# A change to a kernel

A Trainium2 kernel in raw Bass. Each change is traced through the code before it is run; then its result is given, and at the end why.

## The inputs

From the reference program:

~~~python
D_MODEL = 1024
BATCH = 1
SEQ = 256
DEPTH = 1
DEC_BATCH = 1
DEC_SEQ = 64
PAST_LEN = 512
CHUNK = 64
D_MIX = D_MODEL
GLA_HEADS = 4
GLA_WIDTH = D_MIX // 2
GLA_DV = GLA_WIDTH // GLA_HEADS
GLA_DK = GLA_DV // 2
GLA_KW = GLA_HEADS * GLA_DK
GATE_RANK = 16
GATE_TAU = 16.0
POOL_WIDTH = D_MIX - GLA_WIDTH
POOL_GROUPS = 4
POOL_GC = POOL_WIDTH // POOL_GROUPS
POOL_WINDOWS = (2, 4, 8, 16)
POOL_BUF = max(POOL_WINDOWS) - 1
SPLITS = (GLA_KW, 2 * GLA_KW, 2 * GLA_KW + GLA_WIDTH, 2 * GLA_KW + 2 * GLA_WIDTH,
          2 * GLA_KW + 2 * GLA_WIDTH + GATE_RANK)
D_IN = 2 * GLA_KW + 2 * GLA_WIDTH + GATE_RANK + POOL_WIDTH
N_MEM = 256
MEM_HEADS = 4
MEM_HD = D_MODEL // MEM_HEADS
N_EXPERTS = 32
TOP_K = 4
D_FF = D_MODEL
SWIGLU_ALPHA = 1.702
SWIGLU_LIMIT = 7.0
MOE_BLOCK = 128
EPS = 1e-6
kernel_name = "hymba_gla_pool_memxattn_moe_stream_step"
_drawn_inputs = setup_inputs
def setup_inputs(seed: int = 0) -> dict:
    key = jax.random.key(seed)
    ks = iter(jax.random.split(key, 40))
    f32 = jnp.float32
    def nrm(shape, s):
        return jax.random.normal(next(ks), shape, f32) * s
    def gain(n):
        return 1.0 + 0.05 * jax.random.normal(next(ks), (DEPTH, n), f32)
    return {
        "x_prompt": nrm((BATCH, SEQ, D_MODEL), 1.0),
        "x_sample": nrm((DEC_BATCH, DEC_SEQ, D_MODEL), 1.0),
        "mem_prompt": nrm((BATCH, N_MEM, D_MODEL), 1.0),
        "state_gla": nrm((DEPTH, DEC_BATCH, GLA_HEADS, GLA_DK, GLA_DV), 0.5),
        "state_pool": nrm((DEPTH, DEC_BATCH, POOL_BUF, POOL_WIDTH), 1.0),
        "cache_mem_k": nrm((DEPTH, DEC_BATCH, N_MEM, MEM_HEADS, MEM_HD), 1.0),
        "cache_mem_v": nrm((DEPTH, DEC_BATCH, N_MEM, MEM_HEADS, MEM_HD), 1.0),
        "norm_mix": gain(D_MODEL),
        "w_in": nrm((DEPTH, D_MODEL, D_IN), D_MODEL ** -0.5),
        "w_gate": nrm((DEPTH, GATE_RANK, GLA_KW), GATE_RANK ** -0.5),
        "b_gate": nrm((DEPTH, GLA_KW), 0.1),
        "gla_gain": gain(GLA_WIDTH),
        "pool_w": nrm((DEPTH, POOL_GROUPS, POOL_GC, POOL_GC), POOL_GC ** -0.5),
        "pool_scale": gain(POOL_WIDTH),
        "w_out": nrm((DEPTH, D_MIX, D_MODEL), D_MIX ** -0.5),
        "norm_mem_q": gain(D_MODEL),
        "norm_mem_kv": gain(D_MODEL),
        "w_mq": nrm((DEPTH, D_MODEL, D_MODEL), D_MODEL ** -0.5),
        "w_mk": nrm((DEPTH, D_MODEL, D_MODEL), D_MODEL ** -0.5),
        "w_mv": nrm((DEPTH, D_MODEL, D_MODEL), D_MODEL ** -0.5),
        "w_mo": nrm((DEPTH, D_MODEL, D_MODEL), D_MODEL ** -0.5),
        "norm_moe": gain(D_MODEL),
        "w_router": nrm((DEPTH, D_MODEL, N_EXPERTS), D_MODEL ** -0.5),
        "b_router": nrm((DEPTH, N_EXPERTS), 0.01),
        "w_up": nrm((DEPTH, N_EXPERTS, D_MODEL, 2 * D_FF), D_MODEL ** -0.5),
        "b_up": nrm((DEPTH, N_EXPERTS, 2 * D_FF), 0.01),
        "w_down": nrm((DEPTH, N_EXPERTS, D_FF, D_MODEL), D_FF ** -0.5),
        "b_down": nrm((DEPTH, N_EXPERTS, D_MODEL), 0.01),
        "norm_final": gain(D_MODEL)[0],
    }
def setup_inputs(seed=0):
    import zlib
    import numpy as np
    out = dict(_drawn_inputs(seed))
    spreads = {}
    factors = {'norm_mem_q': 2.783, 'b_up': 8.0, 'b_down': 8.0}
    for name, (base, spread) in spreads.items():
        noise = np.random.default_rng([zlib.crc32(name.encode()), seed]).standard_normal(out[name].shape)
        drawn = base * np.exp(spread * noise) if base else spread * noise
        out[name] = __import__('jax').numpy.asarray(drawn.astype(out[name].dtype))
    for name, factor in factors.items():
        out[name] = (out[name] * factor).astype(out[name].dtype)
    return out
~~~

## The kernel

This version passes the check below. Parts that the changes do not touch are left out, as marked.

~~~python
from contextlib import ExitStack, contextmanager
import concourse.bass as bass
from concourse import mybir
F32 = mybir.dt.float32
F32R = mybir.dt.float32r
I32 = mybir.dt.int32
ALU = mybir.AluOpType
ACT = mybir.ActivationFunctionType
AX = mybir.AxisListType
P = 128
D = 1024
KT = D // P
LP, LS = 256, 64
NT = LP + LS
TILES = [(0, 128), (128, 128), (256, 64)]
HEADS, DK, DV = 4, 64, 128
KW, GW = HEADS * DK, HEADS * DV
# ... lines 18 to 20 left out
POOL = 512
BUF = 15
UP_P, UP_S = BUF + LP, BUF + LS
UPAD = UP_P + UP_S
NMEM, AH, AHD = 256, 4, 256
E = 32
# ... lines 27 to 32 left out
COL = dict(q=0, k=KW, v=2 * KW, g=2 * KW + GW, r=2 * KW + 2 * GW, u=2 * KW + 2 * GW + RANK)
class Jobs:
    def __init__(self, table):
        self.job, self.order, count = {}, [], {"A": 0, "D": 0}
        for n, (name, last) in enumerate(table):
            count[last] += 1
            self.job[name] = (n, last, count[last])
            self.order.append((last, count[last]))
    def bank(self, name):
        return self.job[name][0] % 8
    def filled_at(self, name):
        return self.job[name][0] + 1
# ... lines 45 to 49 left out
def job_table():
# ... lines 51 to 53 left out
    t += [(f"KTp{i}", "A") for i in range(4)]
# ... lines 55 to 64 left out
    t += [("o0", "D"), ("o1", "D")]
    t += [(f"oT{i}", "D") for i in range(4)]
    t += [(f"out{i}", "D") for i in range(KT)]
    t += [(f"mq{i}", "D") for i in range(KT)] + [("rms1", "D")]
    t += [(f"s{i}", "A") for i in SCORES]
    t += [("PT4", "D"), ("PT0", "D"), ("PT1", "D"), ("PV4", "A"), ("PV0", "D"), ("PT2", "D"), ("PT3", "D"), ("PV1", "D")]
    t += [("aoT", "D"), ("PV2", "D"), ("PV3", "D")]
    t += [("mo0", "D"), ("mo1", "D")]
    for i in range(2, 7):
        t += [(f"mo{i}", "D"), (f"x2_{i - 2}", "A")]
    t += [("mo7", "D"), ("rpart", "A"), ("x2_5", "A"), ("x2_6", "A"), ("router", "D"), ("x2_7", "A")]
    t += [("rank", "D")]
    return t
def build(nc, a, o):
    J = Jobs(job_table())
    with ExitStack() as ctx:
        sems = {}
        def S(name):
            if name not in sems:
                sems[name] = ctx.enter_context(nc.semaphore(name))
            return sems[name]
# ... lines 86 to 97 left out
        def reg(at, n):
            return place(at, n, 0)
        def parts(at, n, k=KT):
            return place(at, n, 1).rearrange("p (k f) -> p k f", k=k)
        RA, RB0, RB1, RD, RP = 0, 16384, 24576, 32768, 40960
        upA = reg(RA, 16384).rearrange("p (k f) -> p k f", k=KT)
        upB = reg(RB0, 16384).rearrange("p (k f) -> p k f", k=KT)
        wdn = reg(RD, 8192).rearrange("p (k f) -> p k f", k=KT)
        wlast = reg(RA + 8192, 8192).rearrange("p (k f) -> p k f", k=KT)
        c = RP
        def take(n):
            nonlocal c
            r = reg(c, n); c += n
            return r
        ident, iota = take(128), take(128)
        OH_at = c
        tri, ones, below = take(128), take(128), take(128)
        bupT = take(E * 16).rearrange("p (e f) -> p e f", e=E)
        GT_at = c
        wr = take(KT * E).rearrange("p (k e) -> p k e", k=KT)
        gwr = take(KT * E).rearrange("p (k e) -> p k e", k=KT)
        vec = take(40)
        small = take(152)
        brout = take(E)
        g_mix, g_memq, g_memkv, g_moe = (vec[:, 8 * i:8 * i + 8] for i in range(4))
        g_gla, pscale = vec[:, 32:36], vec[:, 36:40]
        XT_at = c; xT = take(2560).rearrange("p (k t) -> p k t", k=KT)
        GX_at = c; take(2560)
        CAT_at = c; catT = take(2560).rearrange("p (k t) -> p k t", k=KT)
        SP_at = c
        upad = take(4 * UPAD).rearrange("p (g t) -> p g t", g=4)
        rstdb = take(NT)
        rT = take(NT)
        wgate = take(KW)
        wr_col = take(KT * 32).rearrange("p (k c) -> p k c", k=KT)
# ... lines 133 to 147 left out
        ms1, rs1, rs1p, rs1n = (small[:, 132 + 3 * i:135 + 3 * i] for i in range(4))
        xtok = reg(RB1, 3072).rearrange("p (i d) -> p i d", i=3)
        mem = reg(GX_at, 2048).rearrange("p (i d) -> p i d", i=2)
        memT = reg(RB1 + 5120, 2048).rearrange("p (k m) -> p k m", k=KT)
        memH, memL = parts(RB1 + 3072, 2048), parts(RB1 + 5120, 2048)
        mem0 = rstdb[:, 0:256]
        wmkH, wmkL = parts(RA, 8192), parts(RB0, 8192)
        wmvH, wmvL = parts(RA + 8192, 8192), parts(RD, 8192)
        qkH, qkL = parts(RD, 4096), parts(RA, 4096)
        vH, vL = parts(RD + 4096, 4096), parts(RA + 4096, 4096)
        gH, gL = parts(RD + 4096, 4096), parts(RA + 8192, 4096)
        uH, uL = parts(RD, 4096), parts(RA + 12288, 4096)
# ... lines 160 to 172 stand in the diff
        kT = reg(RB0 + 7552, 640).rearrange("p (r t) -> p r t", r=2)
        w_qk = reg(RA, 4096).rearrange("p (k f) -> p k f", k=KT)
        w_v = reg(RA + 4096, 4096).rearrange("p (k f) -> p k f", k=KT)
        w_g = reg(RA + 8192, 4096).rearrange("p (k f) -> p k f", k=KT)
        w_u = reg(RA + 12288, 4096).rearrange("p (k f) -> p k f", k=KT)
        la0 = reg(CAT_at, 768).rearrange("p (i f) -> p i f", i=3)
        la1 = reg(CAT_at + 768, 768).rearrange("p (i f) -> p i f", i=3)
        at = RA
        def takeA(n):
            nonlocal at
            r = reg(at, n); at += n
            return r
        bT = takeA(640).rearrange("p (r t) -> p r t", r=2)
        eb = takeA(640).rearrange("p (r t) -> p r t", r=2)
        enb = takeA(640).rearrange("p (r t) -> p r t", r=2)
        ebl = takeA(640).rearrange("p (r t) -> p r t", r=2)
        kdT = takeA(640).rearrange("p (r t) -> p r t", r=2)
        qdz = takeA(1280).rearrange("p (h t) -> p h t", h=4)
        klz = takeA(1280).rearrange("p (c f) -> p c f", c=5)
        AT = takeA(1536).rearrange("p (i h t) -> p i h t", i=3, h=4)
# ... lines 193 to 223 stand in the diff
        U = reg(XT_at, 1024)
        XG = U[:, 0:512]
        sg = U[:, 0:512].rearrange("p (k s) -> p k s", k=KT)
        glu = U[:, 512:1024].rearrange("p (k s) -> p k s", k=KT)
        lin = reg(XT_at + 1024, 512).rearrange("p (k s) -> p k s", k=KT)
        XTe = reg(XT_at + 1536, 512).rearrange("p (q h s) -> p q h s", q=4, h=2)
        lin_last = reg(XT_at + 1536, 512).rearrange("p (k s) -> p k s", k=KT)
        YH_at = XT_at + 2048
        YH = [place(YH_at, 512, 1), place(x_at, 512, 1)]
        Y, YL = reg(x_at + 512, 1024), place(x_at + 512, 1024, 1)
        OH = reg(OH_at, 384).rearrange("p (i s) -> p i s", i=3)
        GT = place(GT_at, NT, 1)
# ... lines 236 to 247 left out
        nfinal = reg(RB0, D)
        wide2 = reg(RB0 + D, 3 * D).rearrange("p (i d) -> p i d", i=3)
        gate_stack, bias_stack = YH[0][0:96, 0:NT], YL[0:96, :]
        filled, freed = S("bank_filled"), {"A": S("bank_read_by_act"), "D": S("bank_read_by_dve")}
        def took(eng, name):
            eng.wait_ge(filled, J.filled_at(name))
        def has(eng, name):
            last, n = J.freed_at(name)
            eng.wait_ge(freed[last], n)
# ... lines 257 to 263 left out
        def high(act, part, whole):
            return act.activation(part, whole, ACT.Copy)
        def low(dve, part, whole, upper):
            return dve.tensor_tensor(part, whole, upper.bitcast(F32), ALU.subtract)
        def product3(pe, out, lhs, rhs, start, stop):
            (lh, ll), (rh, rl) = lhs, rhs
            for n, (l_, r_) in enumerate(((lh, rl), (ll, rh), (lh, rh))):
                ins = pe.matmul(out, l_, r_, start=start and n == 0, stop=stop and n == 2)
            return ins
# ... lines 273 to 276 left out
        def bank(name, n=512, rows=P):
            return ps[0:rows, J.bank(name), 0:n]
# ... lines 279 to 306 left out
        def moe_sync(sp):
# ... lines 308 to 345 left out
            sp.wait_ge(S("v_out"), 16)
            sp.wait_ge(S("states_out"), 32)
            sp.wait_ge(S("hist_out"), 32)
# ... lines 349 to 378 left out
        def down_product(pe, w, k0, nk, rows=lin, at_bank=6):
            for k in range(k0, k0 + nk):
                for n_ in range(2):
                    ins = pe.matmul(ps[64 * n_:64 * n_ + 64, at_bank, :], rows[:, k, :],
# ... lines 383 to 512 left out
        def moe_act(act):
# ... lines 514 to 533 left out
            def one(e, h, pair, first, last):
# ... lines 535 to 552 left out
                if not first:
# ... lines 554 to 559 left out
                    behind = isinstance(e, int) and e >= E - 2
                    if not behind:
# ... lines 562 to 564 left out
                    if not behind:
# ... lines 566 to 602 left out
        def moe_dve(dve):
# ... lines 604 to 710 left out
            with overflowing(dve), dve.Fori(0, E) as e:
                for b in range(1, NBLK):
# ... lines 713 to 721 left out
                    if h == 1:
                        for i, (t0, rows) in enumerate(TILES):
                            dve.wait_ge(S("combine"), pair * 3 + 3 + i + 1)
                            dve.tensor_tensor(acc[0:rows, i, :], ps[0:rows, 4 - 2 * i:6 - 2 * i, :].rearrange("p b f -> p (b f)"),
                                              acc[0:rows, i, :], ALU.add).then_inc(S("combined"), 1)
# ... lines 727 to 743 left out
        def _(sp):
            def load(dst, src, name):
                sp.dma_start(dst, src).then_inc(S(name), 16)
            load(memT[:, 0:2, :], a["memT"][:, 0:2, :], "memT_in0")
            for k in range(4):
                load(wmk[:, k, :], a["w_mk"][:, k, :], f"wmk_in{k}")
                if k == 0:
                    load(memT[:, 2:8, :], a["memT"][:, 2:8, :], "memT_in1")
            for i in (2, 3):
                load(wmk[:, 2 * i:2 * i + 2, :], a["w_mk"][:, 2 * i:2 * i + 2, :], f"wmk_in{i + 2}")
            def load_wmv(i):
                load(wmv[:, 2 * i:2 * i + 2, :], a["w_mv"][:, 2 * i:2 * i + 2, :], f"wmv_in{i}")
            load_wmv(0)
            load_wmv(1)
            load(mem[:, :, :], a["mem_prompt"][0].rearrange("(i p) d -> p i d", p=P), "mem_in")
            load_wmv(2)
            load_wmv(3)
            load(xT[:, :, :], a["xT"], "xT_in")
            load(xtok[:, 0:2, :], a["x_prompt"][0].rearrange("(i p) d -> p i d", p=P), "x_in")
            load(xtok[0:LS, 2, :], a["x_sample"][0], "x_in")
            load(bupT, a["bupT"], "bup_in")
            sp.wait_ge(filled, J.filled_at("K3"))
            load(w_qk, a["w_qk"], "wqk_in")
            load(w_v, a["w_v"], "wv_in")
            sp.wait_ge(filled, J.filled_at("V3"))
            load(w_u, a["w_u"], "wu_in")
# ... lines 770 to 806 stand in the diff
            pool.memset(ident[:, :], 0.0).then_inc(S("const0"), 1)
            pool.memset(tri[:, :], 1.0 / 16.0).then_inc(S("const0"), 1)
            pool.memset(ones[:, :], 1.0).then_inc(S("const0"), 1)
            pool.memset(below[:, :], 1.0).then_inc(S("const0"), 1)
            pool.memset(small[:, :], 1.0).then_inc(S("const0"), 1)
            pool.wait_ge(S("const0"), 1)
            pool.affine_select(out=ident[:, :], in_=ident[:, :], compare_op=ALU.not_equal, fill=1.0, base=0,
                               pattern=[[-1, P]], channel_multiplier=1).then_inc(S("const1"), 1)
            pool.wait_ge(S("const0"), 5)
            pool.dma_start(wr_col, a["w_r"]).then_inc(S("gate_in"), 16)
            pool.dma_start(wgate[0:97, :], a["gate3"]).then_inc(S("gate_in"), 16)
            pool.affine_select(out=tri[:, :], in_=tri[:, :], compare_op=ALU.is_ge, fill=0.0, base=0,
                               pattern=[[1, P]], channel_multiplier=-1).then_inc(S("const2"), 1)
# ... lines 820 to 825 left out
            pool.memset(upad[:, :, 0:BUF], 0.0)
            pool.dma_start(wr, a["w_router"][0].rearrange("(k p) e -> p k e", p=P)).then_inc(S("router_in"), 16)
            pool.dma_start(brout, a["b_router"].broadcast_to([P, E])).then_inc(S("router_in"), 16)
            pool.dma_start(prev, a["prevT"]).then_inc(S("prev_in"), 16)
# ... lines 830 to 832 left out
            pool.dma_start(o["mem_v"][0, 0].rearrange("(i p) h d -> p i (h d)", p=P), Vp[:, :, :]).then_inc(S("v_out"), 16)
            pool.dma_start(Sbuf[4], a["state_gla"][0, 0].rearrange("(r h) d e -> (h d) r e", r=2)).then_inc(S("s0_in"), 16)
# ... lines 835 to 867 left out
            for g in range(4):
                sg_ = (s_a, s_b)[g % 2]
                for t0, n0, u0 in ((0, LP, BUF), (LP, LS, UP_P + BUF)):
# ... lines 871 to 878 left out
            pool.dma_start(o["gla_p"][0, 0].rearrange("(r h) d e -> (h d) r e", r=2), Sbuf[3]).then_inc(S("states_out"), 16)
            pool.dma_start(o["gla_s"][0, 0].rearrange("(r h) d e -> (h d) r e", r=2), Sbuf[5]).then_inc(S("states_out"), 16)
            pool.wait_ge(S("hist_copied"), 2)
            for i, name in enumerate(("pool_p", "pool_s")):
                pool.dma_start(o[name], hist[:, i]).then_inc(S("hist_out"), 16)
            has(pool, "router")
            pool.wait_ge(S("states_out"), 32)
# ... lines 886 to 896 left out
        def _(act):
            def free(ins, name):
                assert J.freed_at(name) == ("A", free.n + 1), name
# ... lines 900 to 906 left out
            def high_memory(w, wH, what, chunks):
                for i in chunks:
                    act.wait_ge(S(f"w{what}_in{i}"), 16)
                    high(act, wH[:, 2 * i:2 * i + 2, :], w[:, 2 * i:2 * i + 2, :]).then_inc(S(f"w{what}H"), 1)
            act.wait_ge(S("memT_in0"), 16)
            high_mem(1)
            for k in range(1, 4):
                act.wait_ge(S(f"wmk_in{k}"), 16)
                high(act, wmkH[:, k, :], wmk[:, k, :]).then_inc(S("wmkH"), 1)
# ... lines 916 to 918 left out
            for i in (2, 3):
                act.wait_ge(S(f"wmk_in{i + 2}"), 16)
                high(act, wmkH[:, 2 * i:2 * i + 2, :], wmk[:, 2 * i:2 * i + 2, :]).then_inc(S("wmkH"), 1)
# ... lines 922 to 935 left out
            for k in range(KT):
                act.activation(gxH[:, k, :], xT[:, k, :], ACT.Copy, scale=g_mix[:, k:k + 1]).then_inc(S("gx"), 1)
# ... lines 938 to 946 left out
            for i in range(4):
                took(act, f"K{i}")
# ... lines 949 to 952 left out
            for i in range(4):
                took(act, f"V{i}")
                free(act.activation(Vp[:, i // 2, 512 * (i % 2):512 * (i % 2) + 512], bank(f"V{i}"), ACT.Copy,
                                    scale=rsm[:, i // 2:i // 2 + 1]), f"V{i}")
            def high_in(name):
                for j, n in enumerate(split_at[name]):
                    _, w, wH, _, rows, cols = split[n - 1]
                    if name == "u":
                        took(act, ("q0", "q1", "k0", "k1")[j])
                    high(act, wH[:, rows, cols], w[:, rows, cols]).then_inc(S("w_inH"), 1)
            took(act, "V3")
            act.wait_ge(S("wqk_in"), 16)
            high_in("qk")
            for i in range(4):
                took(act, f"KTp{i}")
                free(act.activation(KTp[:, 2 * i:2 * i + 2, :].rearrange("p k m -> p (k m)"), bank(f"KTp{i}"),
                                    ACT.Copy), f"KTp{i}")
            act.wait_ge(S("wv_in"), 16)
            high_in("v")
            for j, (i0, ni, n) in enumerate(((0, 2, P), (2, 1, 64))):
                took(act, f"gate{j}")
# ... lines 974 to 984 left out
            for i, (t0, n) in enumerate(TILES):
                took(act, f"v{i}")
# ... lines 987 to 996 left out
            act.activation(upad[:, :, UP_P:UP_P + BUF], prev, ACT.Copy).then_inc(S("prev_copied"), 1)
            act.wait_ge(S("gla_zero"), 2)
            for c_ in range(5):
                i, r0 = c_ // 2, 64 * (c_ % 2)
                j = 0 if i < 2 else 1
                if c_ in (0, 4):
                    took(act, f"klT{j}")
                b = ps[r0:r0 + 64, J.bank(f"klT{j}"), 256 * (i % 2):256 * (i % 2) + 256]
                ins = act.activation(klz[r0:r0 + 64, c_, :], b, ACT.Copy)
                if c_ in (3, 4):
                    free(ins, f"klT{j}")
            has(act, "g3")
            act.activation(sgT_e, sgT_f, ACT.Sigmoid).then_inc(S("g_sigmoid"), 1)
            act.activation(small[:, 145:146], small[:, 146:147], ACT.Sqrt)
            for i in O_ORDER:
                n = TILES[i][1]
                has(act, f"o{i}")
                act.activation(osq[0:n, i, :], otok[0:n, i, :], ACT.Square).then_inc(S("o_sq"), 1)
            act.wait_ge(S("meansq"), 2)
# ... lines 1016 to 1025 stand in the diff
                has(act, name)
                high(act, catH[:, k, :], catT[:, k, :]).then_inc(S("catH"), 1)
            for i, t_end in enumerate((UP_P, UPAD)):
                act.activation(hist[:, i], upad[:, :, t_end - BUF:t_end], ACT.Copy).then_inc(S("hist_copied"), 1)
            for g in range(4):
                high_cat(4 + g, f"pool{g}")
            high_square(2)
            high_square(3)
            for h in range(4):
                high_cat(h, f"oT{h}")
            for k in range(KT):
                has(act, f"out{k}")
                act.activation(gxH[:, k, :], xT[:, k, :], ACT.Copy, scale=g_memq[:, k:k + 1]).then_inc(S("gx1"), 1)
# ... lines 1039 to 1045 left out
            for m, j in enumerate(SCORES):
                took(act, f"s{j}")
                act.wait_ge(S("score_max"), 2 * m + 2)
                for h2 in range(2):
                    dst = probs_s[:, h2, :] if j == SAMPLE else probs_p[:, j // 2, 2 * (j % 2) + h2, :]
# ... lines 1051 to 1056 left out
            took(act, "PV4")
            free(act.activation(ao_s, bank("PV4"), ACT.Copy), "PV4")
            def high_rows(h):
                took(act, f"PV{h}")
                act.activation(aoH[:, 2 * h:2 * h + 2, 0:LP], bank(f"PV{h}").rearrange("p (d l) -> p d l", d=2),
                               ACT.Copy).then_inc(S("aoH"), 1)
            high_rows(0)
            high_rows(1)
            took(act, "aoT")
            act.activation(sample_rows(aoH), bank("aoT").rearrange("p (g b l) -> p b g l", g=4, b=2), ACT.Copy).then_inc(S("aoH"), 1)
# ... lines 1067 to 1070 left out
            def tokens2(j):
                took(act, f"x2_{j}")
# ... lines 1073 to 1076 left out
            for k in range(KT):
                if 2 <= k < 7:
                    tokens2(k - 2)
                has(act, f"mo{k}")
                if k > 3:
                    act.wait_ge(S("sqsum2"), k - 3)
                act.activation(sq2[:, k % 3, :] if k else sq2_sum, xT[:, k, :], ACT.Square).then_inc(S("sq2"), 1)
            took(act, "rpart")
            free(act.activation(rpart, bank("rpart", NT), ACT.Copy), "rpart")
# ... lines 1086 to 1101 left out
        def _(dve):
            def free(ins, name):
                assert J.freed_at(name) == ("D", free.n + 1), (name, free.n)
# ... lines 1105 to 1114 left out
            def low_memory(w, wH, wL, what, i, n):
                dve.wait_ge(S(f"w{what}H"), n)
                low(dve, wL[:, 2 * i:2 * i + 2, :], w[:, 2 * i:2 * i + 2, :], wH[:, 2 * i:2 * i + 2, :]).then_inc(S(f"w{what}L"), 1)
            for k in range(1, 4):
                low_mem(k, k)
                dve.wait_ge(S("wmkH"), k)
                low(dve, wmkL[:, k, :], wmk[:, k, :], wmkH[:, k, :]).then_inc(S("wmkL"), 1)
# ... lines 1122 to 1142 left out
            def low_mix(k):
                dve.wait_ge(S("gx"), k + 1)
                dve.scalar_tensor_tensor(mixL[:, k, :], xT[:, k, :], g_mix[:, k:k + 1], gxH[:, k, :].bitcast(F32),
                                         ALU.mult, ALU.subtract).then_inc(S("gxL"), 1)
            def low_in(name, j):
                n = split_at[name][j]
                dve.wait_ge(S("w_inH"), n)
                _, w, wH, wL, rows, cols = split[n - 1]
                low(dve, wL[:, rows, cols], w[:, rows, cols], wH[:, rows, cols]).then_inc(S("w_inL"), 1)
            took(dve, "K3")
            for k in range(KT):
                low_mix(k)
            took(dve, "rms0")
            free(dve.tensor_copy(rstdb[:, :], bank("rms0", NT)), "rms0")
            has(dve, "rms0")
            took(dve, "r")
# ... lines 1159 to 1162 left out
            for j in range(2):
                low_in("qk", 2 + j)
                took(dve, f"q{j}")
# ... lines 1166 to 1169 left out
            for j, (i0, ni, n) in enumerate(((0, 2, P), (2, 1, 64))):
                took(dve, f"gate{j}")
                dve.tensor_scalar(la0[0:n, i0:i0 + ni, :].rearrange("p i f -> p (i f)"), bank(f"gate{j}", 256 * ni, n),
                                  0.0, None, ALU.min).then_inc(S("gate_min"), 1)
            for j in range(2):
                took(dve, f"k{j}")
# ... lines 1176 to 1182 left out
            for g in range(4):
                if g:
                    low_in("g", g - 1)
                took(dve, f"u{g}")
                b = bank(f"u{g}", NT)
                dve.tensor_tensor(upad[:, g, BUF:UP_P], b[:, 0:LP], rstdb[:, 0:LP], ALU.mult)
                free(dve.tensor_tensor(upad[:, g, UP_P + BUF:UPAD], b[:, LP:NT], rstdb[:, LP:NT], ALU.mult), f"u{g}")
            low_in("g", 3)
            for j in range(2):
                took(dve, f"cum{j}")
# ... lines 1193 to 1210 left out
            for g in range(4):
                took(dve, f"g{g}")
                free(dve.tensor_tensor(sgT[:, g, :], bank(f"g{g}", NT), rstdb[:, :], ALU.mult), f"g{g}")
            for i, (t0, n) in enumerate(TILES):
                took(dve, f"AT{i}")
# ... lines 1216 to 1219 left out
            for c_ in range(NCH):
                took(dve, f"ds{c_}")
                b = bank(f"ds{c_}", 256).rearrange("p (r f) -> p r f", r=2)
                src = {0: None, 1: Sbuf[0], 2: Sbuf[1], 3: Sbuf[2], 4: Sbuf[4]}[c_]
                dst = Sbuf[c_] if c_ < 4 else Sbuf[5]
# ... lines 1225 to 1240 left out
            def rows_out(i):
                n = TILES[i][1]
                took(dve, f"o{i}")
# ... lines 1244 to 1247 left out
            for g in range(4):
                took(dve, f"pool{g}")
                free(dve.tensor_scalar(catT[:, 4 + g, :], bank(f"pool{g}", NT), pscale[:, g:g + 1], None, ALU.mult),
                     f"pool{g}")
            rows_out(0)
            rows_out(1)
            for m, i in enumerate(O_ORDER):
                n = TILES[i][1]
                dve.wait_ge(S("o_sq"), m + 1)
                dve.tensor_reduce(sso[0:n, i, :], osq[0:n, i, :].rearrange("p (h e) -> p h e", h=4), AX.X,
                                  ALU.add).then_inc(S("o_sum"), 1)
            dve.wait_ge(S("o_sum"), 3)
# ... lines 1260 to 1266 stand in the diff
            dve.wait_ge(S("root"), 2)
            dve.reciprocal(small[:, 22:34], small[:, 22:34]).then_inc(S("rstd"), 1)
            dve.wait_ge(S("rstd"), 2)
            for i, (t0, n) in enumerate(TILES):
                v_ = otok[0:n, i, :].rearrange("p (h e) -> p h e", h=4)
                dve.tensor_tensor(v_, v_, rso[0:n, i, :].unsqueeze(2).broadcast_to([n, 4, DV]),
                                  ALU.mult).then_inc(S("o_norm"), 1)
            low_square(0, 4)
            low_square(1, 4)
            dve.wait_ge(S("silu"), 1)
            for h in range(5):
                if h < 4:
                    took(dve, f"oT{h}")
# ... lines 1280 to 1288 left out
            def low_queries(k):
                dve.wait_ge(S("gx1"), 2 * k + 1)
                dve.scalar_tensor_tensor(gxL[:, k, :], xT[:, k, :], g_memq[:, k:k + 1], gxH[:, k, :].bitcast(F32),
# ... lines 1292 to 1297 left out
            for k in range(KT):
                took(dve, f"out{k}")
# ... lines 1300 to 1309 left out
            for k in range(KT):
                took(dve, f"mq{k}")
                free(dve.tensor_copy(aqT[:, k, :], bank(f"mq{k}", NT)), f"mq{k}")
                if k in (1, 4, 7):
                    low_square(7 + k // 3)
            took(dve, "rms1")
# ... lines 1316 to 1322 left out
            def normalise(m):
# ... lines 1324 to 1328 left out
                for h2 in range(2):
                    v_ = probs_s[:, h2, :] if j == SAMPLE else probs_p[:, j // 2, 2 * (j % 2) + h2, :]
                    dve.tensor_scalar(v_, v_, rinv[:, c0 + h2:c0 + h2 + 1], None, ALU.mult).then_inc(S("probs"), 1)
            for m, j in enumerate(SCORES):
                took(dve, f"s{j}")
# ... lines 1334 to 1342 left out
            def turned(h):
                took(dve, f"PT{h}")
                dst = PTs.rearrange("p h i b l -> p (h i b l)") if h == 4 else PTp[:, h, :, :].rearrange("p i l -> p (i l)")
                free(dve.tensor_copy(dst, bank(f"PT{h}")), f"PT{h}")
            def low_rows(h, n):
                dve.wait_ge(S("aoH"), n)
                free(dve.tensor_tensor(aoL[:, 2 * h:2 * h + 2, 0:LP],
                                       bank(f"PV{h}").rearrange("p (d l) -> p d l", d=2), aoH[:, 2 * h:2 * h + 2, 0:LP].bitcast(F32),
# ... lines 1351 to 1360 left out
            dve.wait_ge(S("aoH"), 3)
            free(dve.tensor_tensor(sample_rows(aoL), bank("aoT").rearrange("p (g b l) -> p b g l", g=4, b=2),
                                   sample_rows(aoH).bitcast(F32), ALU.subtract), "aoT")
# ... lines 1364 to 1374 left out
            for k in range(KT):
                took(dve, f"mo{k}")
                free(dve.tensor_tensor(xT[:, k, :], bank(f"mo{k}", NT), xT[:, k, :], ALU.add), f"mo{k}")
                if k > 1:
                    dve.wait_ge(S("sq2"), k)
                    if k > 2:
                        dve.wait_ge(S("sqsum2"), k - 2)
                    dve.tensor_tensor(sq2_sum, sq2_sum, sq2[:, (k - 1) % 3, :], ALU.add).then_inc(S("sqsum2"), 1)
            took(dve, "router")
            router = bank("router", 3 * (E + 1)).rearrange("p (i c) -> p i c", i=3)
            dve.tensor_scalar(rs2[:, 0:2], router[:, 0:2, E], 1.0 / (32 * D), EPS, ALU.mult, ALU.add)
            dve.tensor_scalar(rs2[0:LS, 2:3], router[0:LS, 2, E:E + 1], 1.0 / (32 * D), EPS, ALU.mult,
# ... lines 1387 to 1390 left out
            for i, (t0, n) in enumerate(TILES):
                ins = dve.scalar_tensor_tensor(logit[0:n, i, :], router[0:n, i, 0:E],
                                               rs2[0:n, i:i + 1], brout[0:n, :], ALU.mult, ALU.add)
            free(ins, "router")
            has(dve, "router")
# ... lines 1396 to 1410 left out
            took(dve, "rank")
# ... lines 1412 to 1415 left out
        def _(pe):
            def begin(name):
                before = J.occupant_before(name)
                if before:
                    pe.wait_ge(freed[before[0]], before[1])
            def end(ins):
                ins.then_inc(filled, 1)
            def turn(name, pieces):
                begin(name)
                for c0, src, rows, cols in pieces:
                    ins = pe.transpose(ps[0:cols, J.bank(name), c0:c0 + rows], src, ident[0:rows, 0:rows])
                end(ins)
            def memory_product(what, wH, wL, sem):
                for j in range(4):
                    begin(f"{what}{j}")
                for k in range(KT):
# ... lines 1432 to 1441 left out
                    for j in range(4):
# ... lines 1443 to 1446 left out
                        ins = product3(pe, bank(f"{what}{j}"), (memH[:, k, m], memL[:, k, m]), (wH[:, k, f], wL[:, k, f]),
# ... lines 1448 to 1459 left out
            for k in range(KT):
                g = k % 3
                ins = pe.matmul(ps[32 * g:32 * g + 32, J.bank("r"), 0:NT], wr_col[:, k, :], xT[:, k, :], start=(k < 3),
# ... lines 1463 to 1465 left out
            for j in range(4):
                turn(f"KTp{j}", [(256 * kk + 128 * i, Kp[:, i, 128 * (2 * j + kk):128 * (2 * j + kk) + 128], P, P)
                                 for kk in range(2) for i in range(2)])
            def project3(name, part, cols, rows=P):
                wH, wL = {"qk": (qkH, qkL), "u": (uH, uL), "g": (gH, gL)}[part]
                begin(name)
                for k in range(KT):
                    ins = product3(pe, bank(name, NT, rows), (wH[:, k, cols], wL[:, k, cols]), (gxH[:, k, :], mixL[:, k, :]),
                                   k == 0, k == KT - 1)
                end(ins)
            pe.wait_ge(S("gxL"), 8)
# ... lines 1477 to 1480 left out
            for j, tiles in enumerate(((0, 1), (2,))):
                begin(f"gate{j}")
                for m, i in enumerate(tiles):
                    t0, n = TILES[i]
                    ins = pe.matmul(ps[0:n, J.bank(f"gate{j}"), 256 * m:256 * m + 256], rT[0:97, t0:t0 + n],
# ... lines 1486 to 1490 left out
            for i, (t0, n) in enumerate(TILES):
                begin(f"v{i}")
                for k in range(KT):
                    if i == 0 and k % 2 == 0:
                        pe.wait_ge(S("w_inL"), split_at["v"][k // 2])
                    ins = product3(pe, bank(f"v{i}", 512, n), (gxH[:, k, t0:t0 + n], mixL[:, k, t0:t0 + n]),
# ... lines 1497 to 1513 left out
            for j, tiles in enumerate(((0, 1), (2,))):
                begin(f"klT{j}")
                for m, i in enumerate(tiles):
                    t0, n = TILES[i]
                    for r_ in range(2):
                        ins = pe.transpose(ps[0:n, J.bank(f"klT{j}"), 256 * m + 128 * r_:256 * m + 128 * r_ + 128],
# ... lines 1520 to 1523 left out
            for i, (t0, n) in enumerate(TILES):
                begin(f"AT{i}")
                for h in range(4):
                    ins = pe.matmul(ps[0:n, J.bank(f"AT{i}"), n * h:n * h + n], kdT[:, h // 2, t0:t0 + n],
# ... lines 1528 to 1531 left out
            for c_ in range(NCH):
                i, n = c_ // 2, TILES[c_ // 2][1]
                begin(f"ds{c_}")
                for h in range(4):
                    r0, c0 = 64 * (h % 2), 128 * (h // 2)
                    ins = pe.matmul(ps[r0:r0 + 64, J.bank(f"ds{c_}"), c0:c0 + 128], klz[0:n, c_, 64 * h:64 * h + 64],
                                    vtok[0:n, i, 128 * h:128 * h + 128], start=True, stop=True)
                end(ins)
            def attended(i):
# ... lines 1541 to 1549 left out
                for h in range(4):
                    c0 = 128 * h
                    ins = pe.matmul(ps[0:n, J.bank(f"o{i}"), c0:c0 + 128], AT[0:n, i, h, 0:n], vtok[0:n, i, c0:c0 + 128],
                                    start=True, stop=False, skip_group_check=True)
                    for c_ in ((0, 1), (2, 3), (4,))[i]:
                        if c_ == 0:
                            continue
                        st = Sbuf[c_ - 1] if c_ < 4 else Sbuf[4]
                        r0 = 64 * (c_ % 2)
                        ins = pe.matmul(ps[r0:r0 + 64, J.bank(f"o{i}"), c0:c0 + 128], qdz[:, h, 64 * c_:64 * c_ + 64],
                                        st[:, h // 2, :], start=False, stop=True, skip_group_check=True)
                end(ins)
            attended(2)
            pe.wait_ge(S("pool_diff"), 8)
            pe.wait_ge(S("poolw_in"), 16)
            for g in range(4):
                begin(f"pool{g}")
                end(pe.matmul(bank(f"pool{g}", NT), poolw[:, g, :], invn[:, g, :], start=True, stop=True))
            attended(0)
            attended(1)
# ... lines 1570 to 1576 stand in the diff
            def pool_rows(k):
                if k % 2 == 0:
# ... lines 1579 to 1585 stand in the diff
                pool_rows(k)
            pe.wait_ge(S("o_norm"), 3)
            for h in range(4):
                turn(f"oT{h}", [(t0, otok[0:n, i, 128 * h:128 * h + 128], n, P) for i, (t0, n) in enumerate(TILES)])
            pool_rows(3).then_inc(S("pool_rows_used"), 1)
            has(pe, "oT3")
            for k in range(KT):
                pe.wait_ge(S("wsqL"), 1 + k // 2)
                if k == 4:
                    begin(f"out{k}")
                    pe.wait_ge(S("catL"), 8)
                elif k > 4:
                    begin(f"out{k}")
                if k >= 4:
                    square("out", k, k // 2, (catH, catL), range(4, 8), 4, None)
                for j in range(4):
                    if k == 0:
                        pe.wait_ge(S("catL"), j + 1)
                    ins = square("out", k, k // 2, (catH, catL), range(j, j + 1), None, 3)
                end(ins)
            for k in range(KT):
                pe.wait_ge(S("wsqL"), 5 + k // 2)
                begin(f"mq{k}")
                for j in range(KT):
                    if k == 0:
                        pe.wait_ge(S("gx1L"), j + 1)
                    ins = square("mq", k, 4 + k // 2, (gxH, gxL), range(j, j + 1), 0)
# ... lines 1613 to 1615 left out
            for r0, i, t0, n in ((0, 0, 0, P), (0, 1, P, P), (0, 2, LP, LS), (LS, 2, LP, LS)):
                ins = pe.matmul(ps[r0:r0 + n, J.bank("rms1"), i:i + 1], sq1[:, 0, t0:t0 + n], ones[:, 0:1],
                                start=True, stop=True)
            end(ins)
            for j in SCORES:
                begin(f"s{j}")
                has(pe, "mq7" if j not in (0, 2) else "mq3")
                if j == SAMPLE:
                    pe.wait_ge(S("ks_in"), 16)
                    for h2 in range(2):
                        for d_ in range(2):
                            for half in range(2):
                                k = 4 * half + 2 * h2 + d_
                                ins = pe.matmul(ps[64 * half:64 * half + 64, J.bank(f"s{j}"), 256 * h2:256 * h2 + 256],
                                                aqT[:, k, LP:NT], KTs[:, k, :], start=(d_ == 0), stop=(d_ == 1))
                else:
                    for h2 in range(2):
                        for d_ in range(2):
                            k = 4 * (j % 2) + 2 * h2 + d_
                            ins = pe.matmul(bank(f"s{j}")[:, 256 * h2:256 * h2 + 256], aqT[:, k, P * (j // 2):P * (j // 2) + P],
                                            KTp[:, k, :], start=(d_ == 0), stop=(d_ == 1))
                end(ins)
            def turn_probs(h):
                turn(f"PT{h}", [(256 * i + 128 * l, probs_p[:, l, h, 128 * i:128 * i + 128], P, P)
# ... lines 1640 to 1650 left out
            turn("PT4", [(256 * h + 128 * i, probs_s[:, h, 128 * i:128 * i + 128], P, P) for h in range(2) for i in range(2)])
# ... lines 1652 to 1654 left out
            has(pe, "PT4")
            pe.wait_ge(S("vs_in"), 16)
            for h2 in range(2):
                for i in range(2):
                    for half in range(2):
                        c0 = 512 * half + 256 * h2
                        ins = pe.matmul(ps[64 * half:64 * half + 64, J.bank("PV4"), 256 * h2:256 * h2 + 256],
                                        PTs[:, h2, i, half, :], Vs[:, i, c0:c0 + 256], start=(i == 0), stop=(i == 1))
# ... lines 1663 to 1669 left out
            turn("aoT", [(128 * g, ao_s[:, 128 * g:128 * g + 128], P, P) for g in range(4)])
# ... lines 1671 to 1673 left out
            def tokens2(j):
                has(pe, f"mo{j}")
                begin(f"x2_{j}")
                for i, (t0, n) in enumerate(TILES):
                    ins = pe.transpose(ps[0:n, J.bank(f"x2_{j}"), 128 * i:128 * i + 128], xT[:, j, t0:t0 + n], ident[:, :])
                end(ins)
            for k in range(KT):
                pe.wait_ge(S("wsqL"), 9 + k // 2)
                begin(f"mo{k}")
                if k < 7:
                    for h in range(4):
                        if k == 0:
                            has(pe, f"PV{h}")
                        ins = square("mo", k, 8 + k // 2, (aoH, aoL), range(2 * h, 2 * h + 2), 0)
# ... lines 1688 to 1691 left out
                square("mo", k, 8 + k // 2, (aoH, aoL), range(4), 0)
                has(pe, "mo6")
                pe.wait_ge(S("gwr"), 6)
                begin("rpart")
                part = [ps[32 * g:32 * g + 32, J.bank("rpart"), 0:NT] for g in range(4)]
                for j in range(7):
                    pe.matmul(part[j % 3], gwr[:, j, :], xT[:, j, :], start=(j < 3), stop=(j in (4, 5)))
                end(square("mo", k, 8 + k // 2, (aoH, aoL), range(4, KT), 0))
            pe.wait_ge(S("sqsum2"), 6)
            pe.matmul(part[3], ones[:, 0:32], sq2_sum, start=True, stop=False)
            has(pe, "mo7")
            pe.matmul(part[0], gwr[:, 7, :], xT[:, 7, :], start=False, stop=True)
            pe.wait_ge(S("sq2"), KT)
            end(pe.matmul(part[3], ones[:, 0:32], sq2[:, 1, :], start=False, stop=True))
            tokens2(5)
            tokens2(6)
            has(pe, "rpart")
            begin("router")
            for i, (t0, n) in enumerate(TILES):
                ins = pe.matmul(ps[0:n, J.bank("router"), (E + 1) * i:(E + 1) * (i + 1)], rpart[:, t0:t0 + n], fold,
# ... lines 1712 to 1716 left out
            for i in range(3):
                for j in range(i + 1):
                    m = TILES[j][1]
                    lhs = below16[0:m, :] if j == i else ones16[0:m, :]
                    ins = pe.matmul(ps[:, J.bank("rank"), E * i:E * i + E], lhs, sel[0:m, j, :], start=(j == 0),
# ... lines 1722 to 1724 left out
IN = ["x_prompt", "x_sample", "mem_prompt", "state_gla", "state_pool", "cache_mem_k", "cache_mem_v", "norm_mix",
      "w_in", "w_gate", "b_gate", "gla_gain", "pool_w", "pool_scale", "w_out", "norm_mem_q", "norm_mem_kv", "w_mq",
      "w_mk", "w_mv", "w_mo", "norm_moe", "w_router", "b_router", "w_up", "b_up", "w_down", "b_down", "norm_final"]
OUT = [("y_p", (1, LP, D)), ("y_s", (1, LS, D)), ("gla_p", (1, 1, HEADS, DK, DV)), ("pool_p", (P, 4, BUF)),
       ("mem_k", (1, 1, NMEM, AH, AHD)), ("mem_v", (1, 1, NMEM, AH, AHD)), ("gla_s", (1, 1, HEADS, DK, DV)),
       ("pool_s", (P, 4, BUF))]
PLAIN = ["x_prompt", "x_sample", "mem_prompt", "state_gla", "cache_mem_v", "pool_w", "w_router", "b_router",
         "b_down", "norm_final"]
def kernel(**inputs):
# ... lines 1734 to 1745 left out
    parts = {name: (COL[name], n) for name, n in (("v", GW), ("u", POOL), ("g", GW))}
    parts["qk"] = (COL["q"], 2 * KW)
# ... lines 1748 to 1750 left out
    for name, (c0, n) in parts.items():
# ... lines 1752 to 1754 left out
    for name in ("w_out", "w_mq", "w_mo"):
# ... lines 1756 to 1761 left out
    placed["prevT"] = x["state_pool"][0, 0].reshape(BUF, 4, P).transpose(2, 1, 0)
# ... lines 1763 to 1768 left out
    placed["KTs"] = rows_in(x["cache_mem_k"][0, 0].reshape(NMEM, D).T)
# ... lines 1770 to 1778 left out
    for name in ("pool_p", "pool_s"):
        got[name] = np.ascontiguousarray(got[name].transpose(2, 1, 0)).reshape(1, 1, BUF, POOL)
    return tuple(got[name] for name, _ in OUT)
~~~

## The check

Each version is built for the chip and then run in the instruction-level simulator with its race detector on. The run must end, and the outputs must be finite and agree with the reference within bounds. A version can fail by a data race, a semaphore race, a deadlock, NaN or inf, wrong values, a read of memory that it has not written, or a refusal by the build. The simulator fills memory that was never written with NaN and refuses most reads of bytes that still belong to an earlier tile.

## Change 1, to the kernel above

~~~diff
--- before.py
+++ after.py
@@ -160,13 +160,13 @@
         mixL = parts(RB0, 2560)
         Vp = reg(RB1, 2048).rearrange("p (i d) -> p i d", i=2)
         Kp = reg(CAT_at, 2048).rearrange("p (i d) -> p i d", i=2)
-        KTp = reg(RB1 + 3072, 2048).rearrange("p (k m) -> p k m", k=KT)
-        Vs = reg(RB1 + 5120, 2048).rearrange("p (i d) -> p i d", i=2)
-        Sbuf = [reg(RB1 + 2048 + 256 * i, 256) for i in range(4)] + [reg(RB1 + 7168 + 256 * i, 256) for i in range(3)]
+        KTp = reg(RB1 + 4096, 2048).rearrange("p (k m) -> p k m", k=KT)
+        Vs = reg(RB1 + 2048, 2048).rearrange("p (i d) -> p i d", i=2)
+        Sbuf = [reg(RB0 + 2560 + 256 * i, 256) for i in range(6)]
         Sbuf = [s.rearrange("p (r e) -> p r e", r=2) for s in Sbuf]
         wmk = reg(RB0, 8192).rearrange("p (k f) -> p k f", k=KT)
         wmv = reg(RD, 8192).rearrange("p (k f) -> p k f", k=KT)
-        KTs = reg(RB0 + 2048, 2048).rearrange("p (k m) -> p k m", k=KT)
+        KTs = reg(RB1 + 6144, 2048).rearrange("p (k m) -> p k m", k=KT)
         sgT = reg(RB0 + 4096, 1280).rearrange("p (g t) -> p g t", g=4)
         vtok = reg(RB0 + 5376, 1536).rearrange("p (i d) -> p i d", i=3)
         qT = reg(RB0 + 6912, 640).rearrange("p (r t) -> p r t", r=2)
@@ -193,31 +193,35 @@
         assert at <= 8192
         otok = reg(RA + 8192, 1536).rearrange("p (i d) -> p i d", i=3)
         osq = reg(RA + 9728, 1536).rearrange("p (i d) -> p i d", i=3)
-        hist = reg(RA + 11264, 8 * BUF).rearrange("p (i g t) -> p i g t", i=2, g=4)
+        hist = reg(RA + 12160, 8 * BUF).rearrange("p (i g t) -> p i g t", i=2, g=4)
         s_a = reg(RA + 12288, 4 * UPAD).rearrange("p (g t) -> p g t", g=4)
         s_b = reg(RA + 12288 + 4 * UPAD, 4 * UPAD).rearrange("p (g t) -> p g t", g=4)
         invn = reg(RA + 12288 + 8 * UPAD, 4 * NT).rearrange("p (g t) -> p g t", g=4)
         poolw = reg(GX_at, 512).rearrange("p (g f) -> p g f", g=4)
-        prev = reg(RB1 + 7168 + 512, 4 * BUF).rearrange("p (g t) -> p g t", g=4)
+        prev = take(4 * BUF).rearrange("p (g t) -> p g t", g=4)
         rT_diag = reg(CAT_at + 2048, 384).rearrange("p (i t) -> p i t", i=3)
         sgT_f = reg(RB0 + 4096, 1280)
         sgT_e = reg(RA + 9728, 1280)
         sq1 = reg(SP_at, 2560).rearrange("p (k t) -> p k t", k=KT)
-        rpart = reg(RA + 6656, NT)
+        rpart = reg(RA + 10752, NT)
         below16, ones16 = (reg(GT_at + 64 + 64 * i, 64).bitcast(mybir.dt.bfloat16) for i in range(2))
-        sq2 = reg(RA + 6976, 3 * NT).rearrange("p (k t) -> p k t", k=3)
+        sq2 = reg(RA + 11072, 3 * NT).rearrange("p (k t) -> p k t", k=3)
         aqT = reg(RB0 + 4096, 2560).rearrange("p (k t) -> p k t", k=KT)
-        probs_p = reg(RB0, 2048).rearrange("p (l h m) -> p l h m", l=2, h=4)
+        probs_p = reg(CAT_at, 2048).rearrange("p (l h m) -> p l h m", l=2, h=4)
         probs_s = reg(RB0 + 6656, 512).rearrange("p (h m) -> p h m", h=2)
-        ao_s = reg(RB0 + 7168, 512)
-        PTs = reg(RB0 + 7680, 512).rearrange("p (h i b l) -> p h i b l", h=2, i=2, b=2)
+        ao_s = reg(SP_at + 2048, 512)
+        PTs = reg(CAT_at + 2048, 512).rearrange("p (h i b l) -> p h i b l", h=2, i=2, b=2)
         PTp = reg(SP_at, 2048).rearrange("p (h i l) -> p h i l", h=4, i=2)
-        wsq = reg(RD, 8192).rearrange("p (c k f) -> p c k f", c=4, k=KT)
-        wsqH = [parts(RA + w, 2048) for w in (0, 2048, 12288, 14336)]
-        wsqL = [parts(RD + 2048 * c_, 2048) for c_ in range(4)]
+        sq_at = [RD + 2048 * c_ for c_ in range(4)] * 2 + [RA, RD, RA + 12288, RD + 4096]
+        sq_high = [RA + w for w in (0, 2048, 12288, 14336)] * 2 + [w + 2048 for w in sq_at[8:]]
+        wsq = [reg(w, 2048).rearrange("p (k f) -> p k f", k=KT) for w in sq_at]
+        wsqL, wsqH = [parts(w, 2048) for w in sq_at], [parts(w, 2048) for w in sq_high]
+        def square_in(g):
+            return (f"wmo_in{g - 8}", 16) if g >= 8 else (f"wsq_in{g % 4}", 16 * (g // 4 + 1))
+        sq_behind = [None] * 4 + [f"out{2 * i + 1}" for i in range(4)] + ["mq3", "mq3", "mq7", "mq7"]
         catH, catL = parts(RA + 4096, 2560), parts(CAT_at, 2560)
         gxH, gxL = parts(GX_at, 2560), parts(RA + 8192, 2560)
-        aoH, aoL = gxH, catH
+        aoH, aoL = gxH, gxL
         Hm = reg(GX_at, 3072).rearrange("p (i d) -> p i d", i=3)
         acc = reg(GX_at + 3072, 3072).rearrange("p (i d) -> p i d", i=3)
         x_at = GX_at + 6144
@@ -770,37 +774,53 @@
             load(w_g, a["w_g"], "wg_in")
             has(sp, "V3")
             load(Vs[:, :, :], a["cache_mem_v"][0, 0].rearrange("(i p) h d -> p i (h d)", p=P), "vs_in")
+            load(KTs, a["KTs"], "ks_in")
             sp.wait_ge(filled, J.filled_at("g3"))
             load(poolw, a["pool_w"][0].rearrange("g c d -> c g d"), "poolw_in")
-            load(KTs, a["KTs"], "ks_in")
-            for i in range(4):
-                load(wsq[:, i], a["w_out"][i], f"wsq_in{i}")
+            def load_square(g):
+                w = a[("w_out", "w_mq", "w_mo")[g // 4]]
+                load(wsq[g], w[g % 4], square_in(g)[0])
             def load_up0(i):
                 load(upA[:, 2 * i:2 * i + 2, :], up_src(0)[:, 2 * i:2 * i + 2, :], f"upA_in{i}")
-            has(sp, "oT3")
-            sp.wait_ge(S("hist_out"), 32)
-            for i in range(4):
-                has(sp, f"out{2 * i + 1}")
-                load(wsq[:, i], a["w_mq"][i], f"wsq_in{i}")
-            for i in range(4):
-                has(sp, f"mq{2 * i + 1}")
-                load(wsq[:, i], a["w_mo"][i], f"wsq_in{i}")
-            load_up0(2)
-            has(sp, "PV3")
-            sp.wait_ge(S("v_out"), 16)
-            sp.wait_ge(S("states_out"), 32)
-            for i in range(4):
+            def load_up1(i):
                 load(upB[:, 2 * i:2 * i + 2, :], up_src(1)[:, 2 * i:2 * i + 2, :], f"upB_in{i}")
             def load_down0(i):
                 load(wdn[:, 4 * i:4 * i + 4, :], down_src(0)[:, 4 * i:4 * i + 4, :], f"down_in{i}")
-            has(sp, "mo3")
+            def behind(name):
+                sp.wait_ge(filled, J.filled_at(name))
+            for g in range(4):
+                load_square(g)
+            behind("o1")
+            sp.wait_ge(S("states_out"), 32)
+            load_up1(0)
+            for g in range(4, 8):
+                has(sp, f"out{2 * (g - 4) + 1}")
+                load_square(g)
+            load_up0(1)
+            behind("mq1")
+            load_square(8)
+            load_square(9)
+            behind("mq5")
+            load_square(10)
+            load_square(11)
+            behind("s3")
+            load_up1(3)
+            behind("PT4")
+            load_up1(1)
+            behind("PV3")
+            sp.wait_ge(S("v_out"), 16)
+            load_up1(2)
+            behind("mo1")
             load_up0(0)
+            behind("mo3")
             load_down0(0)
-            has(sp, "mo7")
+            behind("mo5")
             load_up0(3)
-            sp.wait_ge(filled, J.filled_at("router"))
-            load_up0(1)
+            behind("mo7")
             load_down0(1)
+            behind("router")
+            sp.wait_ge(S("hist_out"), 32)
+            load_up0(2)
             moe_sync(sp)
         @block.gpsimd
         def _(pool):
@@ -1016,10 +1036,11 @@
             act.activation(small[:, 22:34], small[:, 22:34], ACT.Sqrt).then_inc(S("root"), 1)
             took(act, f"o{O_ORDER[-1]}")
             def high_square(g, rows=KT):
-                act.wait_ge(S(f"wsq_in{g % 4}"), (g // 4 + 1) * 16)
+                name, count = square_in(g)
+                act.wait_ge(S(name), count)
                 if g >= 4:
-                    took(act, f"{('out', 'mq', 'mo')[g // 4 - 1]}{2 * (g % 4) + 1}")
-                high(act, wsqH[g % 4][:, 0:rows], wsq[:, g % 4, 0:rows]).then_inc(S("wsqH"), 1)
+                    took(act, sq_behind[g])
+                high(act, wsqH[g][:, 0:rows], wsq[g][:, 0:rows]).then_inc(S("wsqH"), 1)
             high_square(0, 4)
             high_square(1, 4)
             def high_cat(k, name):
@@ -1260,7 +1281,7 @@
             dve.tensor_scalar(small[:, 22:34], small[:, 10:22], 1.0 / DV, EPS, ALU.mult, ALU.add).then_inc(S("meansq"), 1)
             def low_square(g, rows=KT):
                 dve.wait_ge(S("wsqH"), g + 1)
-                low(dve, wsqL[g % 4][:, 0:rows], wsq[:, g % 4, 0:rows], wsqH[g % 4][:, 0:rows]).then_inc(S("wsqL"), 1)
+                low(dve, wsqL[g][:, 0:rows], wsq[g][:, 0:rows], wsqH[g][:, 0:rows]).then_inc(S("wsqL"), 1)
             def low_cat(k, n):
                 dve.wait_ge(S("catH"), n)
                 low(dve, catL[:, k, :], catT[:, k, :], catH[:, k, :]).then_inc(S("catL"), 1)
@@ -1570,7 +1591,7 @@
             def square(name, k, g, x, js, start=None, stop=KT - 1):
                 for j in js:
                     cols = slice(128 * (k % 2), 128 * (k % 2) + 128)
-                    ins = product3(pe, bank(f"{name}{k}", NT), (wsqH[g % 4][:, j, cols], wsqL[g % 4][:, j, cols]),
+                    ins = product3(pe, bank(f"{name}{k}", NT), (wsqH[g][:, j, cols], wsqL[g][:, j, cols]),
                                    (x[0][:, j, :], x[1][:, j, :]), j == start, j == stop)
                 return ins
             has(pe, "pool3")
@@ -1579,7 +1600,7 @@
                     pe.wait_ge(S(f"wsq_in{k // 2}"), 16)
                 begin(f"out{k}")
                 for j in range(4, 8):
-                    ins = pe.matmul(bank(f"out{k}", NT), wsq[:, k // 2, j, 128 * (k % 2):128 * (k % 2) + 128],
+                    ins = pe.matmul(bank(f"out{k}", NT), wsq[k // 2][:, j, 128 * (k % 2):128 * (k % 2) + 128],
                                     catT[:, j, :], start=(j == 4), stop=False)
                 return ins
             for k in range(3):
~~~

### Trace

1. Hunks in order.
 - Hunk 1 (buffers): `KTp` and `Vs` move inside RB1, and `KTs` moves from RB0 into RB1. `Sbuf` becomes six slots at RB0+2560.
 - Hunk 2 (buffers): `hist`, `rpart`, `sq2`, `probs_p`, `ao_s`, `PTs` move and `prev` takes new space. `wsq`, `wsqH`, `wsqL` become lists of 12, with `square_in` and `sq_behind`; `aoL` becomes `gxL`.
 - Hunk 3 (sp): the load order is rewritten, `wmo_in*` is new, and `behind` waits on `filled`.
 - Hunks 4 to 7: `high_square`, `low_square`, `square` and `pool_rows` index by g.

2. Addresses in words: RA 0, RB0 16384, RB1 24576, RD 32768. Adding the takes gives XT 42848, GX 45408, CAT 47968, SP 50528. With upad at 1400, rstdb and rT at 320 each, wgate and wr_col at 256 each, `c` is 53080 after `wr_col`. Lines 133 to 147 are left out.

3. Does `prev` fit? It needs 60 words, ending at 53140 if no hidden take precedes it, or 212,560 bytes. The Trainium skill's SBUF page gives about 208 KiB usable, about 212,800 bytes, so only about 240 bytes remain on the visible sum. The size in `place` and any hidden takes are not printed. Existing buffers already end at 53088 (`sq1`, `Y`). This stays a risk without a finding.

4. `prev` contents: `pool.dma_start(prev, a["prevT"])` writes it and the ACT copy into `upad` reads it. If it starts at 53080, `sq1` and `ao_s` share its first 8 words. `sq1` belongs to the `rms1` stage and `ao_s` to PV4, long after ACT's copy. Closed.

5. Sbuf spans RB0+2560..4096; `mixL` ends at 2560 and `sgT` starts at 4096. Index 6 is gone; printed uses are 0..5, and the old slot 6 started exactly at `prev`. Can the state load into `Sbuf[4]` hit `wmkL`, which lies there for the K product? It is issued after the `mem_v` output, which needs V3's `Vp`. The waits at 830 to 832 are left out, but the passing version already needed V3 complete before that output. V comes after K. Closed to that extent.

6. RB1: Vp 0..2048, Vs 2048..4096, KTp 4096..6144, KTs 6144..8192, with no overlap. Vs and KTs are loaded after `has(sp, "V3")`. memH (3072..5120) and memL (5120..7168) are read by PE until V3 is filled, and freed implies filled. ACT writes KTp after `took(act, "KTp0")`, and those transposes follow V on PE. Does Vs run over `xtok[2]` (2048..3072) too early? The reader of xtok is in left-out lines; Vp already overwrites tiles 0 and 1 of the same tensor at V0, before V3 is freed. No printed line shows tile 2 read later.

7. First squares: g 0..3 at RD+2048g load after g3 is filled, the same gate as before. `square_in` gives `wsq_in0..3` at 16. For g 4..7 it gives 32, matching a second load after `has(sp, "out1")`, ..., `"out7"`. For g 8..11 it gives `wmo_in0..3` at 16, one load each. No wait can be met by a different increment.

8. w_mo placement. g8: RA, high half RA+2048. g9: RD, high RD+2048. g10: RA+12288, high RA+14336. g11: RD+4096, high RD+6144.
 - After `behind("mq1")`, g8 lands on `wsqH[4]` and g9 on `wsqL[4]`. Both serve only mq0 and mq1: free.
 - The high halves overwrite `wsqH[5]` and `wsqL[5]`, used by mq2 and mq3; `sq_behind` names "mq3". Right.
 - After `behind("mq5")`, g10 and g11 land on `wsqH[6]` and `wsqL[6]`; the high halves wait for "mq7". Right.
 - DVE's own `low` reads of those parts precede PE through `wsqL`.

9. Does the later `mq3` wait deadlock? DVE in the mq loop calls `low_square(7 + k // 3)` at k=1, 4, 7, so g = 7, 8, 9. At k=4 it waits for `wsqH` 9, which needs mq3 filled and g8 loaded after mq1. DVE has already taken mq4, so both are behind it. At k=7, g9 needs the same mq3. At k=1, g7 needs only out7 and its reload. g10 and g11 need mq7, which needs none of them. The exact place of the ACT calls is left out, but no cycle appears.

10. `behind("o1")` plus `states_out` 32, then `load_up1(0)` on RB0..4096. `mixL` was last used by projections. `attended(2)`, `(0)`, `(1)` makes o1 the last PE reader of Sbuf, and the DMA outputs of `Sbuf[3]` and `Sbuf[5]` are awaited. The pool queue issues those before `has(pool, "router")`, so sp is not waiting on a later stage. w_out was queued earlier, so `pool_rows` is fed.

11. `load_up0(1)` covers RA+4096..8192 after out7 is freed. `catH` (4096..6656) was last read by out7. `aoL` no longer sits there, and `rpart` and `sq2` moved out. The location of `sq2_sum` is left out. A 320-word buffer does not fit after the old `sq2`, 7936..8192, so nothing printed puts it here.

12. RA+8192..12288 now holds gxL/aoL to 10752, rpart to 11072, sq2 to 12032, hist 12160..12280. These are disjoint, and `s_a` starts at 12288. `aoL` is written from PV on, after mq7 finished with gxL. `osq` and `gL` were done before sq2's first write at mo1. `load_up0(2)` comes last, after router is filled and `hist_out` 32: router has read rpart, and PE waited `sqsum2` 6 and `sq2` 8 before that. The removed early `hist_out` wait is thus replaced where it matters.

13. Attention buffers. `probs_p` at CAT..2048 and `PTs` at CAT+2048..2560 replace `catL`, dead after out7; scores follow mq3. `acc` covers CAT+512 onward, but the x2 stages come after all PV banks. `PTp` is SP..2048 and `ao_s` SP+2048..2560, disjoint; `sq1` is finished at rms1, before PV4. Element types and engines are unchanged.

14. upB loads: slice 3 (KTp, KTs) after s3; slice 1 (aqT, probs_s) after PT4; slice 2 (Vp, Vs) after PV3 and `v_out`. PT4 follows every score job, and PV3 is the last PV. Is s3 the last score? `SCORES` is left out. The wait `"mq7" if j not in (0, 2) else "mq3"` puts 0 and 2 early, and PT4 and PT0 precede PT2 and PT3, which fits 4 before 1 and 3. An order ending in 1 or 4 would race, but no printed line shows it.

15. Remaining loads: upA0 after mo1 (g8), down0 after mo3 (g9), upA3 after mo5 (g10), down1 after mo7 (g11). Each frees exactly its pair, as mo k uses g = 8 + k//2. `filled` is raised by PE alone, and MATMULs complete in program order by the Trainium skill's TensorE page, so the count certifies earlier reads.

16. Weighing: no printed access lacks an order. The riskiest new one is `load_up1(3)` over KTp and KTs while scores may run, closed by `behind("s3")` if s3 is last. Next come the space for `prev` and the unseen `sq2_sum`. The forecast is a pass.

Verdict before the run: it passes the check (chance of passing: 77 in 100).

### Result

The version passed the check. It also gave the right result on a Trainium2 chip.

## Why change 1 passed

A near version failed with a semaphore race:

~~~text
SemaphoreRace: SP (I-105) increments semaphore 129:wsq_in3 from 32 to 48 and is not ordered after Activation (I-660)'s wait for it >= 32, which can be met by SP (I-98) (incremented it to 32) and also by this update: on hardware the wait may pass after either.
~~~

From that version to this one:

~~~diff
--- before.py
+++ after.py
@@ -217,4 +217,6 @@
         wsq = [reg(w, 2048).rearrange("p (k f) -> p k f", k=KT) for w in sq_at]
         wsqL, wsqH = [parts(w, 2048) for w in sq_at], [parts(w, 2048) for w in sq_high]
+        def square_in(g):
+            return (f"wmo_in{g - 8}", 16) if g >= 8 else (f"wsq_in{g % 4}", 16 * (g // 4 + 1))
         sq_behind = [None] * 4 + [f"out{2 * i + 1}" for i in range(4)] + ["mq3", "mq3", "mq7", "mq7"]
         catH, catL = parts(RA + 4096, 2560), parts(CAT_at, 2560)
@@ -778,5 +780,5 @@
             def load_square(g):
                 w = a[("w_out", "w_mq", "w_mo")[g // 4]]
-                load(wsq[g], w[g % 4], f"wsq_in{g % 4}")
+                load(wsq[g], w[g % 4], square_in(g)[0])
             def load_up0(i):
                 load(upA[:, 2 * i:2 * i + 2, :], up_src(0)[:, 2 * i:2 * i + 2, :], f"upA_in{i}")
@@ -1035,5 +1037,6 @@
             took(act, f"o{O_ORDER[-1]}")
             def high_square(g, rows=KT):
-                act.wait_ge(S(f"wsq_in{g % 4}"), (g // 4 + 1) * 16)
+                name, count = square_in(g)
+                act.wait_ge(S(name), count)
                 if g >= 4:
                     took(act, sq_behind[g])
~~~

The fragile place is the early load of g11, the third of its square. The new code issues g11 after only `behind("mq5")`. `mq5` waits `S("wsqL")` at 5 + 5 // 2 = 7, so it proves g4 to g6 split, not g7. ACT's wait for g7 may therefore still be pending, and g7's own load may not have landed, when SP issues g11.

In the near version g11 used `f"wsq_in{g % 4}"`, so both g7 and g11 raised `wsq_in3`. The message shows this: SP (I-105) takes it from 32 to 48 with no order after Activation (I-660)'s wait for >= 32, whose proper source is SP (I-98). I-105 is g11's load and I-660 the wait in `high_square(7)`, read from the counts.

The rule behind the message: a wait must not be meetable by an increment that is ordered neither after the wait nor after the increments that the wait counts. The Trainium skill's DMA page warns likewise of two DMAs in flight on one semaphore.

`square_in` gives g8 to g11 their own `wmo_in0..3`, each with one load and a wait at 16. `wsq_in3` then ends at 32. In the starting kernel the shared name was protected by `has(sp, f"mq{2 * i + 1}")`: `mq7` had to be read before that third load, and `mq7` needs g7. The passing version also ran right on the chip.

The trace in hindsight. The forecast was right. Step 7 decided it: separate names for g8 to g11, one load each at 16. It counted the loads but did not notice that `mq5` leaves g11's load unordered after both g7's load and g7's wait, which is why the shared name failed.

Step 6 is false at "Vp already overwrites tiles 0 and 1 of the same tensor at V0": V0 writes only 512 words of tile 0, and V0 to V3 together cover both tiles.

Steps 3, 6, 11 and 14 rested on left-out lines. The pass settles, for the simulator, that `prev` fits, that Vs over `xtok` tile 2 is safe, that `sq2_sum` is not harmed and that `behind("s3")` suffices. The chip result adds one correct run.

To carry over. When a reload is moved earlier behind a weaker gate, check that the gate still orders it after every wait on the earlier count of the same semaphore, or after the increments which that wait counts; otherwise the reload needs a stronger gate or its own semaphore.
